# A change to a kernel

A Trainium2 kernel in Tile. Each change is traced through the code before it is run; then its result is given, and at the end why.

## The inputs

From the reference program:

~~~python
D_MODEL = 1024
BATCH = 1
SEQ = 256
DEPTH = 2
HEAD_DIM = 64
MOBA_HEADS = D_MODEL // (2 * HEAD_DIM)
NSA_HEADS = D_MODEL // (2 * HEAD_DIM)
NSA_KV_GROUPS = 2
NSA_HPG = NSA_HEADS // NSA_KV_GROUPS
MOBA_BLOCK = 256
MOBA_TOPK = 3
CMP_LEN = 32
CMP_STRIDE = 16
SLC_BLOCK = 64
SLC_TOPN = 16
WINDOW = 512
Q_CHUNK = 128
RMS_EPS = 1e-6
NEG = -1e9
FORCE_BONUS = 1e4
MOBA_W = MOBA_HEADS * HEAD_DIM
NSA_W = NSA_HEADS * HEAD_DIM
KV_W = NSA_KV_GROUPS * HEAD_DIM
SPLITS = [MOBA_W] * 4 + [NSA_W] + [KV_W] * 6 + [3 * NSA_HEADS] + [NSA_W]
D_IN = sum(SPLITS)
kernel_name = "hybrid_moba_nsa_sandwich_adaln"
_drawn_inputs = setup_inputs
def setup_inputs(seed: int = 0) -> dict:
    key = jax.random.key(seed)
    ks = jax.random.split(key, 16)
    L, D, dh = DEPTH, D_MODEL, HEAD_DIM
    nrm = lambda k, shape, s: jax.random.normal(k, shape, jnp.float32) * s
    return {
        "x": nrm(ks[0], (BATCH, SEQ, D), 1.0),
        "c": nrm(ks[1], (BATCH, D), 1.0),
        "w_ada": nrm(ks[2], (L, D, 3 * D), D ** -0.5),
        "b_ada": nrm(ks[3], (L, 3 * D), 0.01),
        "g_pre": 1.0 + nrm(ks[4], (L, D), 0.1),
        "g_post": 1.0 + nrm(ks[5], (L, D), 0.1),
        "w_in": nrm(ks[6], (L, D, D_IN), D ** -0.5),
        "w_out": nrm(ks[7], (L, D, D), D ** -0.5),
        "pe_k": nrm(ks[8], (L, CMP_LEN, dh), 0.1),
        "pe_v": nrm(ks[9], (L, CMP_LEN, dh), 0.1),
        "w_ck1": nrm(ks[10], (L, CMP_LEN * dh, dh), (CMP_LEN * dh) ** -0.5),
        "w_ck2": nrm(ks[11], (L, dh, dh), dh ** -0.5),
        "w_cv1": nrm(ks[12], (L, CMP_LEN * dh, dh), (CMP_LEN * dh) ** -0.5),
        "w_cv2": nrm(ks[13], (L, dh, dh), dh ** -0.5),
    }
def setup_inputs(seed=0):
    import zlib
    import numpy as np
    out = dict(_drawn_inputs(seed))
    spreads = {}
    factors = {'b_ada': 3.149, 'pe_k': 8.0}
    for name, (base, spread) in spreads.items():
        noise = np.random.default_rng([zlib.crc32(name.encode()), seed]).standard_normal(out[name].shape)
        drawn = base * np.exp(spread * noise) if base else spread * noise
        out[name] = __import__('jax').numpy.asarray(drawn.astype(out[name].dtype))
    for name, factor in factors.items():
        out[name] = (out[name] * factor).astype(out[name].dtype)
    return out
~~~

## The kernel

This version passes the check below. Parts that the changes do not touch are left out, as marked.

~~~python
import numpy as np
import concourse.bacc as bacc
import concourse.bass as bass
import concourse.tile as tile
from concourse import mybir
from concourse.bass_utils import run_bass_kernel_spmd
from concourse.masks import make_identity
F32 = mybir.dt.float32
F32R = mybir.dt.float32r
BF16 = mybir.dt.bfloat16
AF = mybir.ActivationFunctionType
OP = mybir.AluOpType
AX = mybir.AxisListType
PSUM = bass.MemoryType.PSUM
P = 128
S = 256
D = 1024
NT = S // P
KK = D // P
HD = 64
NH = 8
NG = 2
NBLK = 4
T_PAD = 16
# ... lines 25 to 28 left out
SLOPES = [2.0 ** (-(h + 1)) for h in range(NH)]
O_QM, O_KM, O_VM, O_ZM = 0, 512, 1024, 1536
O_QN = 2048
O_KC, O_VC, O_KS, O_VS, O_KW, O_VW = 2560, 2688, 2816, 2944, 3072, 3200
O_GL = 3328
O_ZN = 3352
D_IN = 3864
UNIT = 1024
STAGES = [(0, 1), (1, 1), (2, 2), (4, 2), (6, 2)]
HIGH_ENGINE = (1, 2, 2, 1, 1)
# ... lines 39 to 51 stand in the diff
    def __init__(self, tc, ins, out):
        self.tc = tc
        self.nc = tc.nc
        self.I = ins
        self.out = out
        self.depth = ins["w_ada"].shape[0]
# ... lines 58 to 64 stand in the diff
        self.n += 1
        return f"{base}_{self.n}"
    def tl(self, pool, shape, tag, dtype=F32, bufs=None):
        kw = {} if bufs is None else {"bufs": bufs}
        return pool.tile(shape, dtype, name=self.nm(tag), tag=tag, **kw)
    def constants(self):
        nc = self.nc
        cp = self.cp
        self.ident = cp.tile([P, P], F32, name="ident")
        make_identity(nc, self.ident)
        self.ones = cp.tile([P, 32], F32, name="ones")
        nc.vector.memset(self.ones, 1.0)
# ... lines 77 to 99 left out
        for qt in range(NT):
# ... lines 101 to 130 left out
        pc = self.tl(self.ps, [P, 512], "tr", bufs=2)
# ... lines 132 to 139 left out
    def load_mod_rows(self, l):
        self.rows = self.tl(self.mp, [40, P], "modrows")
        for n, a, b in (("b_ada", 0, 24), ("g_pre", 24, 32), ("g_post", 32, 40)):
            self.nc.sync.dma_start(self.rows[a:b, :],
                                   self.I[n][l].rearrange("(k p) -> k p", p=P))
    def mod_rows(self, bank=("tr", 2)):
        nc = self.nc
        pt = self.tl(self.ps, [P, 512], bank[0], bufs=bank[1])
        nc.tensor.transpose(pt[:, :40], self.rows, self.ident[:40, :40])
        mc = self.tl(self.mp, [P, 40], "modb", bufs=2)
        nc.vector.tensor_copy(mc, pt[:, :40])
        nc.vector.tensor_scalar_add(mc[:, 8:16], mc[:, 8:16], 1.0)
        self.mb = mc
        self.mod = self.tl(self.mp, [P, 24], "mod", bufs=2)
    def ada_loads(self, l, spec, slots=None):
        wv = self.I["w_ada"][l].rearrange("(k p) c -> p k c", p=P)
        nk = UNIT // (spec[0][2] * P)
        units = []
        for u in range(KK // nk):
            for part, k0, n in spec:
                if slots:
                    raw = slots[len(units)].rearrange("p (k c) -> p k c", k=nk)
                else:
                    raw = self.tl(self.rp, [P, nk, n * P], "raw")
                c0 = part * D + k0 * P
                self.nc.sync.dma_start(raw, wv[:, u * nk:(u + 1) * nk, c0:c0 + n * P])
                units.append(raw)
        return units
    def ada_on_pe(self, pm, spec, i, raw, done=0):
        n = spec[0][2]
        nk = UNIT // (n * P)
        turns = 4 // (n * len(spec))
        first = done // len(spec) * nk
        u, part = divmod(i, len(spec))
        for j in range(nk):
            k = u * nk + j
            for c in range(n):
                r = part * n + c if turns == 1 else part + 2 * (k % 2)
                self.nc.tensor.matmul(pm[32 * r:32 * r + 32, :P], self.csz[:, k, :],
                                      raw[:, j, c * P:(c + 1) * P],
                                      start=first <= k < first + turns,
                                      stop=k >= KK - turns and not done)
    def ada_on_dve(self, spec, units):
        nc = self.nc
        w = spec[0][2] * P
        nk = UNIT // w
        acc = self.tl(self.wp, [P, 512], "acc", bufs=2)
        for i, raw in enumerate(units):
            out = acc[:, (i % len(spec)) * w:(i % len(spec) + 1) * w]
            for j in range(nk):
                k = (i // len(spec)) * nk + j
                if k == 0:
                    nc.vector.tensor_scalar_mul(out, raw[:, j], self.cs[:, k:k + 1])
                else:
                    nc.vector.scalar_tensor_tensor(
                        out=out, in0=raw[:, j], scalar=self.cs[:, k:k + 1], in1=out,
                        op0=OP.mult, op1=OP.add)
        return acc
    def ada_sum(self, pm, acc, start=True):
        for j in range(4):
# ... lines 200 to 213 stand in the diff
        m = self.mod.rearrange("p (a k) -> p a k", k=KK)[box]
        at = lambda c: cols[:, c:c + parts * n].rearrange("p (a k) -> p a k", k=n)
        nc.vector.tensor_add(m, at(0), self.mb[:, :24].rearrange("p (a k) -> p a k", k=KK)[box])
        if n * parts < 4:
            nc.vector.tensor_add(m, m, at(2))
        for part, k0, n in spec:
            if part:
                c = part * 8 + k0
# ... lines 222 to 236 stand in the diff
            self.nc.tensor.matmul(pw[:, :P], self.ident, self.ident, start=True, stop=True)
    def gate_rows(self):
        nc = self.nc
        pt = self.tl(self.ps, [P, 512], "tr", bufs=2)
        nc.tensor.transpose(pt[:KK, :P], self.mod[:, 16:24], self.ident)
        row = self.tl(self.mp, [KK, P], "grow")
        nc.scalar.copy(row, pt[:KK, :P])
        dr = self.dp.tile([KK, P], F32, name=self.nm("gdram"), tag="gdram")
        nc.sync.dma_start(dr, row)
        G = self.tl(self.mp, [P, D], "modG")
        nc.sync.dma_start(G, dr.rearrange("k p -> (k p)").unsqueeze(0).broadcast_to([P, D]))
        return G
# ... lines 249 to 257 left out
    def xhat_square(self, t, pool, tag):
        h = self.tl(pool, [P, D], tag)
        ssq = self.tl(self.sp, [P, 2], "ssq")
        for half in range(2):
            cs = slice(half * 512, (half + 1) * 512)
            self.square(h[:, cs], self.x[t][:, cs], ssq[:, half:half + 1])
        return h, ssq
# ... lines 265 to 269 left out
    def hnorm(self, t):
# ... lines 271 to 274 left out
        ts = slice(t * P, (t + 1) * P)
# ... lines 276 to 293 left out
        raw = self.tl(self.rp, [P, UNIT], "raw")
# ... lines 295 to 301 left out
    def split_hi(self, unit, tags=None, eng=None):
        raw, nk, n = unit
        hi = self.tl(self.mp if tags else self.hp, [P, UNIT], tags[0] if tags else "hi", F32R)
# ... lines 305 to 309 left out
    def split_lo(self, unit, hi, tags=None):
        raw, nk, n = unit
        lo = self.tl(self.mp if tags else self.hp, [P, UNIT], tags[1] if tags else "lo", F32R)
# ... lines 313 to 315 left out
    def split(self, unit, tags=None):
        return self.split_lo(unit, self.split_hi(unit, tags), tags)
    def load_split(self, pieces, nk, n, tags=None):
        return self.split(self.load(pieces, nk, n), tags)
    def weights(self, w, cols, tags=()):
        n = sum(b - a for a, b in cols)
        step = UNIT // n
        wv = w.rearrange("(k p) c -> p k c", p=P)
        parts = []
        for k0 in range(0, KK, step):
            nk = min(step, KK - k0)
            hv, lv = self.load_split([wv[:, k0:k0 + nk, a:b] for a, b in cols], nk, n,
                                     tags[k0 // step] if k0 // step < len(tags) else None)
            parts += [(hv[:, j], lv[:, j]) for j in range(nk)]
        return parts
    def mm3(self, out, aH, aL, bH, bL, first, last):
        nc = self.nc
        nc.tensor.matmul(out, aL, bH, start=first, stop=False)
        nc.tensor.matmul(out, aH, bL, start=False, stop=False)
        nc.tensor.matmul(out, aH, bH, start=False, stop=last)
    def tok_mm(self, t, parts, evac):
        n = parts[0][0].shape[-1]
        pj = self.tl(self.ps, [P, 512], "pj", bufs=3)
        ts = slice(t * P, (t + 1) * P)
        for k in range(KK):
# ... lines 341 to 360 stand in the diff
        for i, n in enumerate(("pe_k", "pe_v")):
            nc.sync.dma_start(pe[16 * i:16 * i + 16, :],
                              self.I[n][l].rearrange("(m r) d -> m (r d)", r=2))
        ppe = self.tl(self.ps, [P, 512], "tr", bufs=2)
        nc.tensor.transpose(ppe[:, :32], pe, self.ident[:32, :32])
        R = self.cmpR = self.tl(self.mp, [P, 2, 8, 34], "cmpR")
        for i in range(2):
            src = pj[:, i * S:(i + 1) * S].rearrange("p (a m r) -> p a m r", m=8, r=2)
            for g in range(NG):
                for r in range(2):
                    o = R[r * HD:(r + 1) * HD, i, :, g * 16:(g + 1) * 16].rearrange("p m a -> p a m")
                    s = src[g * HD:(g + 1) * HD, :, :, r]
                    if (g + r) % 2:
                        nc.scalar.copy(o, s)
                    else:
# ... lines 376 to 382 stand in the diff
        w1v = []
        for n in ("w_ck1", "w_cv1"):
# ... lines 385 to 391 stand in the diff
        ph = self.tl(self.ps, [P, 512], "sc", bufs=2)
        for m in range(16):
            for i in range(2):
                nc.tensor.matmul(ph[i * HD:(i + 1) * HD, :33], w1v[i][:, m, :],
                                 R[:, i, m % 8, m // 8:m // 8 + 33],
                                 start=(m == 0), stop=(m == 15))
        hid = self.tl(sp, [P, 32], "hid", bufs=1)
        pb = self.tl(sp, [P, 1], "pbias", bufs=1)
        nc.vector.tensor_copy(pb, ph[:, 32:33])
        nc.vector.tensor_scalar_add(hid, ph[:, :32], pb)
        u = self.tl(sp, [P, 32], "gu", bufs=1)
        nc.vector.tensor_mul(u, hid, hid)
        nc.vector.tensor_scalar(u, u, 0.044715, 1.0, op0=OP.mult, op1=OP.add)
        nc.vector.tensor_mul(u, u, hid)
        nc.scalar.activation(u, u, AF.Tanh, scale=0.7978845608028654)
# ... lines 407 to 415 stand in the diff
        nc.vector.tensor_copy(self.kbd[0:HD, :, 0:16],
                              pk[0:HD, :32].rearrange("p (g t) -> p g t", g=NG))
        nc.vector.tensor_copy(self.kbd[HD:P, :, 16:32],
                              pk[HD:P, :32].rearrange("p (g t) -> p g t", g=NG))
# ... lines 420 to 442 stand in the diff
        nc.vector.tensor_reduce(mx, s, axis=AX.X, op=OP.max)
        nc.vector.tensor_tensor(s, s, mx.unsqueeze(2).broadcast_to([P, n, T_PAD]), op=OP.subtract)
        nc.scalar.activation(sv, sv, AF.Exp)
        sm = self.tl(self.sp, [P, n], "csm", bufs=1)
        nc.vector.tensor_reduce(sm, s, axis=AX.X, op=OP.add)
        nc.vector.reciprocal(sm, sm)
        nc.vector.tensor_mul(sm, sm, self.valid.rearrange("p q h -> p (q h)"))
        nc.vector.tensor_mul(sm.rearrange("p (q h) -> p q h", q=NT),
# ... lines 451 to 456 stand in the diff
                                sv[:, qt * P:(qt + 1) * P], self.ident)
        self.pct = self.tl(self.mp, [P, S], "pct")
        nc.scalar.copy(self.pct, pt[:, :S])
    def softmax(self, sc, h, spans, w):
        nc = self.nc
        n = len(spans)
        s = self.tl(self.wp, [P, 512], "S")
        mn = self.tl(self.sp, [P, n], "mn")
        sm = self.tl(self.sp, [P, n], "sm")
        for i, (a, b) in enumerate(spans):
            nc.vector.tensor_tensor_reduce(
                out=s[:, a:b], in0=sc[:, a:b], in1=self.bias[:, h, S - (b - a):S],
                scale=-1.0, scalar=3.0e38, op0=OP.add, op1=OP.min, accum_out=mn[:, i:i + 1])
            nc.scalar.activation(s[:, a:b], s[:, a:b], AF.Exp, bias=mn[:, i:i + 1], scale=-1.0,
                                 accum_out=sm[:, i:i + 1])
        nc.vector.reciprocal(sm, sm)
# ... lines 473 to 541 stand in the diff
                o = av[j * HD:(j + 1) * HD, :]
                vc = slice(h * HD, (h + 1) * HD)
                if kt == 0:
                    nc.tensor.matmul(o[:, :S], self.vm[:, 0, vc], pts[j][:, :S],
                                     start=True, stop=False)
                else:
                    nc.tensor.matmul(o[:, P:S], self.vm[:, 1, vc], pts[j][:, S:],
                                     start=False, stop=True)
        self.gate_out(av, b)
    def gate_out(self, av, blk):
        nc = self.nc
        y = self.tl(self.mp, [P, S], "ytmp", bufs=1)
        nc.vector.scalar_tensor_tensor(out=y, in0=av[:, :S], scalar=0.5,
                                       in1=self.z[blk // 4][:, blk % 4, :],
                                       op0=OP.mult, op1=OP.mult)
        nc.scalar.copy(self.yH[:, blk, :], y)
        nc.vector.tensor_sub(self.yL[:, blk, :], y, self.yH[:, blk, :].bitcast(F32))
    def out_weights(self, l, i):
        w = self.I["w_out"][l].rearrange("(k p) c -> p k c", p=P)
        k0 = (4, 0)[i]
        for c in range(4):
# ... lines 563 to 588 stand in the diff
        y = self.tl(self.tp, [P, D], "wide")
        part = None
        for i, (cs, po) in enumerate(pos):
            ssq = self.tl(self.sp, [P, 1], f"ssq{i}")
            junk = self.tl(self.wp, [P, 512], "S")
            self.square(junk[:, :po.shape[-1]], po, ssq)
            if i == len(pos) - 1:
                r = self.rstd(part, ssq)
            elif i:
# ... lines 598 to 607 left out
    def ev_a(self, t, pj):
# ... lines 609 to 613 left out
    def ev_v(self, a, b):
        return lambda t, pj: self.nc.scalar.copy(self.vm[:, t, a:b], pj)
    def ev_k(self, pj):
        nc = self.nc
        self.kH = self.tl(self.tp, [P, NG, 2, S], "wide", F32R)
        self.kL = self.tl(self.tp, [P, NG, 2, S], "wide", F32R)
# ... lines 620 to 645 left out
    def ev_q(self, dst, i, scale=0.125):
        return lambda pj: self.nc.scalar.activation(
            dst[:, 2 * i:2 * i + 2].rearrange("p b q -> p (b q)"), pj, AF.Copy, scale=scale)
    def ev_z(self, side, i):
        nc = self.nc
        def f(pj):
            o = self.z[side][:, 2 * i:2 * i + 2].rearrange("p b q -> p (b q)")
            nc.scalar.activation(o, pj, AF.Tanh, scale=0.5)
            nc.vector.scalar_tensor_tensor(out=o, in0=o, scalar=1.0, in1=pj,
                                           op0=OP.add, op1=OP.mult)
        return f
    def start_layer(self):
        self.hH = self.tl(self.mp, [P, KK, S], "hH", F32R)
        self.hL = self.tl(self.mp, [P, KK, S], "hL", F32R)
        self.vsw = self.tl(self.mp, [P, NT, 256], "vsw")
        self.gate = self.tl(self.mp, [P, NT, 24], "gate")
    def alloc_q(self):
        self.qn = self.tl(self.mp, [P, NBLK, S], "modG")
        self.qs = [self.tl(self.mp, [P, NBLK, S], f"qs{j}", F32R) for j in range(2)]
    COLS_A = [(O_VS, O_VS + 128), (O_VW, O_GL + 24)]
    VM0 = 232
    COLS_A0 = COLS_A + [(O_VM, O_VM + VM0)]
    COLS_C = [(O_KC, O_KC + 256)]
    COLS_K = [(O_KS, O_KS + 128), (O_KW, O_KW + 128)]
    def first_layer_start(self):
# ... lines 671 to 675 left out
        spec = [[(0, k, n), (1, k, n)] for k, n in STAGES]
        def loads(s):
            k, n = STAGES[s]
            slots = []
            while len(slots) < 2 * n:
                tag, m = tags.pop(0)
                t = self.tl(self.mp, [P, m, UNIT], tag)
                slots += [t[:, i] for i in range(m)]
            ada = self.ada_loads(l, spec[s], slots)
            ks = slice(k, k + n)
            cols = [self.COLS_A0, [(O_KC, O_KS + 128), (O_KW, O_KW + 128)],
                    [(O_QN, O_QN + 512)], [(O_ZN, O_ZN + 256)]]
            return ada, [self.load([wv[:, ks, a:b] for a, b in c], n, sum(b - a for a, b in c))
                         for c in cols]
        self.load_mod_rows(0)
        ua, uw = loads(0)
        self.warm(WARM[0])
# ... lines 693 to 699 stand in the diff
        pm = self.tl(self.ps, [P, 512], "av", bufs=1)
        def xt(t, q):
            pt = self.tl(self.ps, [P, 512], "tr", bufs=2)
            for j in range(4):
                k = q * 4 + j
                nc.tensor.transpose(pt[:, j * P:(j + 1) * P], xh[t][:, k * P:(k + 1) * P],
                                    self.ident)
            o = xT[q][:, :, t * P:(t + 1) * P]
            pv = pt.rearrange("p (j c) -> p j c", j=4)
            if q:
                nc.scalar.copy(o, pv)
# ... lines 711 to 730 left out
        def project_cols(ks, w, b):
            dst = banks[b // 2]
            w = w[1 + b // 4]
            bs = slice(b % 4 * P, (b % 4 + 1) * P)
# ... lines 735 to 738 left out
        for s, (k0, n) in enumerate(STAGES):
# ... lines 740 to 749 left out
            if s + 1 < len(STAGES):
                ua, uw = loads(s + 1)
                on_dve = ON_VECTOR[s]
                if on_dve:
                    acc = self.ada_on_dve(spec[s + 1], ua[:on_dve])
# ... lines 755 to 759 left out
            for b in range(10):
                if s + 1 < len(STAGES):
                    if b == 0:
                        pm = self.tl(self.ps, [P, 512], "tr", bufs=2)
# ... lines 764 to 766 left out
                    if ADA_AT[s][1] == b:
                        if on_dve:
                            self.ada_sum(pm, acc, False)
                        ev = self.ada_rows(pm)
                    if ADA_AT[s][2] == b:
                        self.ada_cols(spec[s + 1], ev)
                project_cols(ks, w, b)
        return pA, pC, pK, pQ, banks[4]
    def first_layer_rest(self, pA, pC, pK, pQ, pZ):
        nc = self.nc
        self.tables()
        for t in range(NT):
            self.ev_a(t, pA[t][:, :280])
            nc.scalar.copy(self.vm[:, t, :self.VM0], pA[t][:, 280:])
        self.ev_k(pK)
        self.compress_in(0, pC)
        self.alloc_q()
# ... lines 784 to 885 stand in the diff
            self.constants()
            self.load_x_c()
# ... lines 888 to 896 stand in the diff
    for name in NAMES:
        a = np.ascontiguousarray(inputs[name])
        key = f"in_{name}_dram"
        arrays[key] = a
        aps[name] = nc.dram_tensor(key, a.shape, mybir.dt.from_np(a.dtype),
                                   kind="ExternalInput").ap()
    out = nc.dram_tensor("out_0_dram", tuple(inputs["x"].shape), F32,
                         kind="ExternalOutput").ap()
# ... lines 905 to 908 left out
~~~

## The check

Each version is built for the chip and then run in the instruction-level simulator with its race detector on. The run must end, and the outputs must be finite and agree with the reference within bounds. A version can fail by a data race, a semaphore race, a deadlock, NaN or inf, wrong values, a read of memory that it has not written, or a refusal by the build. The simulator fills memory that was never written with NaN and refuses most reads of bytes that still belong to an earlier tile. Tile gives a tile its slot at its first write; tiles of one tag take their slots in the order in which the code first writes them, while other ready work may be reordered; a deadlock over slots is found when the kernel is built. The race detector takes semaphore waits and drains, with what follows from them, as order. Queue order serves between TensorE's matmuls and transposes, except in the row-tile case below; on another engine it does not order a compute instruction's write after an earlier compute instruction's read, whatever the distance. It also counts as data races, when nothing orders them, two engines on one PSUM bank and 32-partition quadrant, reads included; two matmuls from different row tiles of one tiling mode into one bank and quadrant; and two Pool instructions in which different Q7 cores both read or both write the same 16 partitions, the cores being counted from each operand's start partition. A wait on an engine's compute instruction covers its earlier compute instructions. Most reads of SBUF or PSUM bytes last written under another tensor's name are refused, padding included.

## Change 1, to the kernel above

~~~diff
--- before.py
+++ after.py
@@ -39,13 +39,21 @@
 ON_VECTOR = (0, 0, 2, 2)
 ADA_AT = [((1, 1), 2, 3), ((0, 0, 2, 2), 2, 3), ((6, 6), 6, 6), ((2, 5), 5, 6)]
 WARM = (1, 13, 6)
-PLAN = """
-0zn1 0cmp0 0cmp1 0vm0 0nsa0 0nsa3 0km0 0km1 0nsa2 0nsa1 0zm0 0wo0 0gate0 0qm0 0gate1 0gate2
-0qm1 0moba1 0next0 0next1:p 0moba0:s 0zm1:d 0next2 0moba2 0moba3:v 0next3 0wo1 0next4 0out0
-0post0 1h0 0out1 0post1 1V00:d 1h1 1V10 0na 1A0 1V01:d 1C:d 1V11 1A1 1K:d 1Q0 1Q1 1cmp0
-1cmp1 1zn1 1nsa2 1zn0 1nsa0:s 1qm0 1nsa1:t 1qm1 1gate0 1km1:d 1km0 1zm0 1nsa3:v 1moba0:tv
-1moba1:tv 1gate1 1zm1 1moba2 1moba3:s 1gate2 1wo0 1wo1 1out0 1post0 1out1 1post1
-""".split()
+PLANS = ["""
+c0 nS00 zn1.0 nS01 c1 g0 zn1.1 nT00 c2 nS10 vm.0 nT01 c3 vm.1 nS11 km0.0 c4 nT10 nS20 km0.1 nV0 g1
+nT11 qm0.0 nS21 nV1 G qm0.1 nT20 nS30 zm0.0 nT21 nS31 zm0.1 nV2 x0 x1 km1.0 nT30 mS0 km1.1 nT31 x2
+qm1.0 nV3 mT0 mS1 qm1.1 mV0 x3 zm1.0 mT1 mS2 zm1.1 mV1 x4 out0.0 out0.1 mT2 mS3 out1.0 mV2 out1.1
+mT3 out1.2 mV3 out0.2 out0.3 post0
+out1.3 out1.4 out1.5 post1
+""", """
+h0 A.0 V0.0 V1.0 h1 A.1 V0.1 V1.1 K.0 K.1 Q0.0 Q0.1 nS00 C.0 nS01 C.1 nT00 Q1.0 c0 nT01 Q1.1 c1
+nS10 zn0.0 c2 nS11 zn0.1 c3 qm0.0 nT10 c4 qm0.1 nV0 nS20 km0.0 nT11 nS21 km0.1 nV1 g0 nT20 zn1.0
+nT21 nS30 zn1.1 nV2 g1 nS31 zm0.0 nT30 mS0 zm0.1 nT31 G qm1.0 nV3 mT0 mS1 qm1.1 mV0 km1.0 mT1
+km1.1 mV1 mS2 zm1.0 mS3 zm1.1 mT2 out0.0 out0.1 mV2 mT3 out1.0 out1.1 mV3 out1.2 out0.2 out0.3 post0
+out1.3 out1.4 out1.5 post1
+"""]
+AHEAD = 4
+ON_DVE = {"1V0", "1V1"}
 NAMES = ["x", "c", "w_ada", "b_ada", "g_pre", "g_post", "w_in", "w_out",
          "pe_k", "pe_v", "w_ck1", "w_ck2", "w_cv1", "w_cv2"]
 class Trunk:
@@ -58,7 +66,8 @@
         self.n = 0
         self.how = ""
         self.used = set()
-        self.parts, self.pv, self.z = {}, {}, [None, None]
+        self.parts, self.z = {}, [None, None]
+        self.w, self.acc, self.prob, self.pts, self.po = {}, {}, {}, {}, {}
     def pool(self, name, bufs=1, **kw):
         return self.stack.enter_context(self.tc.tile_pool(name=name, bufs=bufs, **kw))
     def nm(self, base):
@@ -200,14 +209,15 @@
             self.nc.tensor.matmul(pm[32 * j:32 * j + 32, :P], self.ones,
                                   acc[:, j * P:(j + 1) * P], start=start, stop=True)
     def ada_rows(self, pm):
-        ev = self.tl(self.wp, [P, P], "accr", bufs=2)
+        ev = self.tl(self.wp, [P, P], "accr", bufs=1)
         self.nc.scalar.copy(ev, pm[:, :P])
         return ev
     def ada_cols(self, spec, ev):
-        nc = self.nc
         pc = self.tl(self.ps, [P, 512], "tr", bufs=2)
-        nc.tensor.transpose(pc[:, :P], ev, self.ident)
-        cols = pc[:, :P].rearrange("p (j r) -> p j r", r=32)[:, :, 0]
+        self.nc.tensor.transpose(pc[:, :P], ev, self.ident)
+        self.ada_mod(spec, pc[:, :P].rearrange("p (j r) -> p j r", r=32)[:, :, 0])
+    def ada_mod(self, spec, cols):
+        nc = self.nc
         part, k0, n = spec[0]
         parts = len(spec)
         box = (slice(None), slice(part, part + parts), slice(k0, k0 + n))
@@ -222,15 +232,15 @@
                 gc = 24 + 8 * (part - 1) + k0
                 nc.vector.tensor_mul(self.mod[:, c:c + n], self.mod[:, c:c + n],
                                      self.mb[:, gc:gc + n])
-    def ada(self, l, spec, on_pe):
-        units = self.ada_loads(l, spec)
-        pm = self.tl(self.ps, [P, 512], "tr", bufs=2)
-        if on_pe:
-            for i, raw in enumerate(units):
-                self.ada_on_pe(pm, spec, i, raw)
-        else:
-            self.ada_sum(pm, self.ada_on_dve(spec, units))
-        self.ada_cols(spec, self.ada_rows(pm))
+    def ada_start(self, l, spec):
+        self.acc[spec[0]] = self.ada_on_dve(spec, self.ada_loads(l, spec))
+    def ada_end(self, spec):
+        acc = self.acc.pop(spec[0])
+        pc = self.tl(self.ps, [P, 512], "tr", bufs=2)
+        for j in range(4):
+            self.nc.tensor.matmul(pc[:, j:j + 1], acc[:, j * P:(j + 1) * P], self.ones[:, 0:1],
+                                  start=True, stop=True)
+        self.ada_mod(spec, pc[:, :4])
     def warm(self, n):
         pw = self.tl(self.ps, [P, 512], "av", bufs=1)
         for _ in range(n):
@@ -341,20 +351,16 @@
             hv, lv = parts[k]
             self.mm3(pj[:, :n], self.hH[:, k, ts], self.hL[:, k, ts], hv, lv, k == 0, k == KK - 1)
         evac(t, pj[:, :n])
-    def col_chunk(self, l, cols, evac, t=None):
-        if t in (None, 0):
-            self.chunk = (self.weights(self.I["w_in"][l], cols),
-                          self.tl(self.ps, [P, 512], "pj", bufs=3))
-        parts, pj = self.chunk
-        lo, hi = (0, S) if t is None else (t * P, (t + 1) * P)
-        for b in range(2):
-            bs = slice(b * P, (b + 1) * P)
-            for k in range(KK):
-                hv, lv = parts[k]
-                self.mm3(pj[:, b * S + lo:b * S + hi], hv[:, bs], lv[:, bs],
-                         self.hH[:, k, lo:hi], self.hL[:, k, lo:hi], k == 0, k == KK - 1)
-        if hi == S:
-            evac(pj)
+    def col_piece(self, parts, b, evac):
+        if b == 0:
+            self.pj = self.tl(self.ps, [P, 512], "pj", bufs=3)
+        bs = slice(b * P, (b + 1) * P)
+        for k in range(KK):
+            hv, lv = parts[k]
+            self.mm3(self.pj[:, b * S:(b + 1) * S], hv[:, bs], lv[:, bs],
+                     self.hH[:, k], self.hL[:, k], k == 0, k == KK - 1)
+        if b == 1:
+            evac(self.pj)
     def compress_in(self, l, pj):
         nc = self.nc
         pe = self.tl(self.mp, [2 * 16, P], "pe")
@@ -376,7 +382,7 @@
                         nc.vector.tensor_copy(o, s)
             nc.vector.tensor_copy(R[:, i, :, 32:34].rearrange("p m c -> p c m"),
                                   ppe[:, i * 16:i * 16 + 16].rearrange("p (c m) -> p c m", c=2))
-    def compress_out(self, l):
+    def cmp0(self, l):
         nc = self.nc
         sp = self.sp
         R = self.cmpR
@@ -385,7 +391,7 @@
             w1 = self.tl(self.rp, [P, 16, HD], "raw")
             nc.sync.dma_start(w1, self.I[n][l].rearrange("(m p) c -> p m c", p=P))
             w1v.append(w1)
-        w2 = self.tl(self.mp, [P, P], "w2")
+        w2 = self.w2 = self.tl(self.mp, [P, P], "w2")
         nc.sync.dma_start(w2[0:HD, 0:HD], self.I["w_ck2"][l])
         nc.sync.dma_start(w2[0:HD, HD:P], self.I["w_ck2"][l])
         nc.sync.dma_start(w2[HD:P, 0:HD], self.I["w_cv2"][l])
@@ -407,9 +413,13 @@
         nc.vector.tensor_scalar(u, u, 1.0, 0.5, op0=OP.add, op1=OP.mult)
         gel = self.tl(sp, [P, NG, 16], "gelu", bufs=1)
         nc.vector.tensor_mul(gel.rearrange("p g t -> p (g t)"), u, hid)
-        grep = self.tl(sp, [P, NG, 4, 16], "gelr", bufs=1)
+        self.gel = gel
+        grep = self.grep = self.tl(sp, [P, NG, 4, 16], "gelr", bufs=1)
         for g in range(NG):
             nc.vector.tensor_copy(grep[HD:P, g], gel[HD:P, g:g + 1, :].broadcast_to([HD, 4, 16]))
+    def cmp1(self):
+        nc = self.nc
+        w2, gel, grep = self.w2, self.gel, self.grep
         pk = self.tl(self.ps, [P, 512], "tr", bufs=2)
         nc.tensor.matmul(pk[:, :32], w2[0:HD, :], gel[0:HD].rearrange("p g t -> p (g t)"),
                          start=True, stop=True)
@@ -420,23 +430,26 @@
         pv = self.tl(self.ps, [P, 512], "tr", bufs=2)
         nc.tensor.matmul(pv[:, :HD], grep[HD:P].rearrange("p g j t -> p (g j t)"),
                          w2[HD:P, 0:HD], start=True, stop=True)
-        self.vx = self.tl(self.mp, [P, NH, HD], "vx")
+        self.vx = self.tl(self.mp, [P, NH, HD], "cmpR")
         nc.vector.tensor_tensor(
             self.vx, pv[:, :HD].unsqueeze(1).broadcast_to([P, NH, HD]),
             self.hmask.unsqueeze(2).broadcast_to([P, NH, HD]), op=OP.mult)
-    def cmp_attn(self):
+    def cmp2(self):
         nc = self.nc
         pt = self.tl(self.ps, [P, 512], "tr", bufs=2)
         for b in range(NBLK):
             nc.tensor.matmul(pt[b * 32:b * 32 + 32, :S], self.kbd[:, b // 2, :],
                              self.qn[:, b, :], start=True, stop=True)
-        st = self.tl(self.wp, [P, 512], "S")
-        nc.scalar.copy(st[:, :S], pt[:, :S])
+        self.cst = self.tl(self.wp, [P, S], "S")
+        nc.scalar.copy(self.cst, pt[:, :S])
+    def cmp3(self):
+        nc = self.nc
+        st = self.cst
         sc = self.tl(self.ps, [P, 512], "sc", bufs=2)
         for qt in range(NT):
             nc.tensor.transpose(sc[:, qt * P:(qt + 1) * P], st[:, qt * P:(qt + 1) * P], self.ident)
         n = NT * NH
-        s = self.tl(self.wp, [P, n, T_PAD], "S")
+        s = self.cpr = self.tl(self.wp, [P, n, T_PAD], "S")
         sv = s.rearrange("p n t -> p (n t)")
         nc.vector.tensor_add(sv, sc[:, :n * T_PAD], self.cbias.rearrange("p q h t -> p (q h t)"))
         mx = self.tl(self.sp, [P, n], "cmx", bufs=1)
@@ -451,6 +464,9 @@
                              sm.rearrange("p (q h) -> p q h", q=NT),
                              self.gate.rearrange("p q (h i) -> p q h i", i=3)[:, :, :, 0])
         nc.vector.tensor_mul(s, s, sm.unsqueeze(2).broadcast_to([P, n, T_PAD]))
+    def cmp4(self):
+        nc = self.nc
+        sv = self.cpr.rearrange("p n t -> p (n t)")
         pt = self.tl(self.ps, [P, 512], "tr", bufs=2)
         for qt in range(NT):
             nc.tensor.transpose(pt[:, qt * P:(qt + 1) * P],
@@ -473,69 +489,75 @@
         if w is not None:
             nc.vector.tensor_mul(sm, sm, w)
         for i, (a, b) in enumerate(spans):
-            if b - a > P and "v" not in self.how or "s" in self.how:
+            if b - a > P:
                 nc.scalar.activation(s[:, a:b], s[:, a:b], AF.Copy, scale=sm[:, i:i + 1])
             else:
                 nc.vector.tensor_scalar_mul(s[:, a:b], s[:, a:b], sm[:, i:i + 1])
         return s
-    def transposed(self, blocks, alt):
+    def transposed(self, blocks):
         nc = self.nc
         pt = self.tl(self.ps, [P, 512], "tr", bufs=2)
         for i, blk in enumerate(blocks):
             nc.tensor.transpose(pt[:, i * P:(i + 1) * P], blk, self.ident)
         ps = self.tl(self.pp, [P, 3 * P], "PT")
-        if alt and "t" in self.how:
-            nc.vector.tensor_copy(ps, pt[:, :3 * P])
-        else:
-            nc.scalar.copy(ps, pt[:, :3 * P])
+        nc.scalar.copy(ps, pt[:, :3 * P])
         return ps
-    def nsa_block(self, b):
+    def nsa_scores(self, b, j):
+        nc = self.nc
+        g, h = b // 2, 2 * b + j
+        self.prob[b, j] = []
+        for qt in range(NT):
+            nk = (qt + 1) * P
+            sc = self.tl(self.ps, [P, 512], "sc", bufs=2)
+            o = sc[:, :2 * nk].rearrange("p (i k) -> p i k", i=2)
+            q = self.qs[j][:, b, qt * P:(qt + 1) * P]
+            nc.tensor.matmul(o, q, self.kL[:, g, :, :nk], start=True, stop=False)
+            nc.tensor.matmul(o, q, self.kH[:, g, :, :nk], start=False, stop=True)
+            self.prob[b, j].append(self.softmax(sc, h, [(0, nk), (nk, 2 * nk)],
+                                                self.gate[:, qt, 3 * h + 1:3 * h + 3]))
+    def nsa_turn(self, b, j):
+        s0, s1 = self.prob.pop((b, j))
+        self.pts[b, j] = [self.transposed([s0[:, i * P:(i + 1) * P], s1[:, i * S:i * S + P],
+                                           s1[:, i * S + P:(i + 1) * S]]) for i in range(2)]
+    def nsa_values(self, b):
         nc = self.nc
         g = b // 2
+        pts = [self.pts.pop((b, j)) for j in range(2)]
         av = self.tl(self.ps, [P, 512], "av", bufs=1)
-        pts = []
+        o = [av[j * HD:(j + 1) * HD, :] for j in range(2)]
         for j in range(2):
-            h = 2 * b + j
-            s01 = []
-            for qt in range(NT):
-                nk = (qt + 1) * P
-                sc = self.tl(self.ps, [P, 512], "sc", bufs=2)
-                o = sc[:, :2 * nk].rearrange("p (i k) -> p i k", i=2)
-                q = self.qs[j][:, b, qt * P:(qt + 1) * P]
-                nc.tensor.matmul(o, q, self.kL[:, g, :, :nk], start=True, stop=False)
-                nc.tensor.matmul(o, q, self.kH[:, g, :, :nk], start=False, stop=True)
-                s01.append(self.softmax(sc, h, [(0, nk), (nk, 2 * nk)],
-                                        self.gate[:, qt, 3 * h + 1:3 * h + 3]))
-            pts.append([self.transposed([s01[0][:, i * P:(i + 1) * P],
-                                         s01[1][:, i * S:i * S + P],
-                                         s01[1][:, i * S + P:(i + 1) * S]], i)
-                        for i in range(2)])
+            nc.tensor.matmul(o[j][:, :S], self.vx[:, 2 * b + j, :], self.pct,
+                             start=True, stop=False)
+        for kt in range(2):
+            for i in range(2):
+                vc = slice(i * P + g * HD, i * P + (g + 1) * HD)
+                for j in range(2):
+                    if kt == 0:
+                        nc.tensor.matmul(o[j][:, :S], self.vsw[:, 0, vc], pts[j][i][:, :S],
+                                         start=False, stop=False)
+                    else:
+                        nc.tensor.matmul(o[j][:, P:S], self.vsw[:, 1, vc], pts[j][i][:, S:],
+                                         start=False, stop=(i == 1))
+        self.gate_out(av, 4 + b)
+    def moba_scores(self, b):
+        nc = self.nc
+        rows = [slice(j * HD, (j + 1) * HD) for j in range(2)]
+        sc = [self.tl(self.ps, [P, 512], "sc", bufs=2) for _ in range(2)]
         for j in range(2):
-            h = 2 * b + j
-            nc.tensor.matmul(av[j * HD:(j + 1) * HD, :S], self.vx[:, h, :], self.pct,
-                             start=True, stop=False)
-        for i in range(2):
-            for j in range(2):
-                o = av[j * HD:(j + 1) * HD, :]
-                vc = slice(i * P + g * HD, i * P + (g + 1) * HD)
-                nc.tensor.matmul(o[:, :S], self.vsw[:, 0, vc], pts[j][i][:, :S],
-                                 start=False, stop=False)
-                nc.tensor.matmul(o[:, P:S], self.vsw[:, 1, vc], pts[j][i][:, S:],
-                                 start=False, stop=(i == 1))
-        self.gate_out(av, 4 + b)
-    def moba_block(self, b):
-        nc = self.nc
+            nc.tensor.matmul(sc[j][:, 0:P], self.qm[rows[j], b, 0:P], self.km[rows[j], b, 0:P],
+                             start=True, stop=True)
+        for j in range(2):
+            nc.tensor.matmul(sc[j][:, P:3 * P], self.qm[rows[j], b, P:S], self.km[rows[j], b, :],
+                             start=True, stop=True)
+        self.prob[b] = [self.softmax(sc[j], 2 * b + j, [(0, P), (P, 3 * P)], None)
+                        for j in range(2)]
+    def moba_turn(self, b):
+        self.pts[b] = [self.transposed([s[:, i * P:(i + 1) * P] for i in range(3)])
+                       for s in self.prob.pop(b)]
+    def moba_values(self, b):
+        nc = self.nc
+        pts = self.pts.pop(b)
         av = self.tl(self.ps, [P, 512], "av", bufs=1)
-        pts = []
-        for j in range(2):
-            rows = slice(j * HD, (j + 1) * HD)
-            sc = self.tl(self.ps, [P, 512], "sc", bufs=2)
-            nc.tensor.matmul(sc[:, 0:P], self.qm[rows, b, 0:P], self.km[rows, b, 0:P],
-                             start=True, stop=True)
-            nc.tensor.matmul(sc[:, P:3 * P], self.qm[rows, b, P:S], self.km[rows, b, :],
-                             start=True, stop=True)
-            s = self.softmax(sc, 2 * b + j, [(0, P), (P, 3 * P)], None)
-            pts.append(self.transposed([s[:, i * P:(i + 1) * P] for i in range(3)], j))
         for kt in range(2):
             for j in range(2):
                 h = 2 * b + j
@@ -563,26 +585,25 @@
             hv, lv = self.load_split([w[:, k0:k0 + 4, c * 256:c * 256 + 256]], 4, 256)
             for j in range(4):
                 self.parts[c, k0 + j] = (hv[:, j], lv[:, j])
-    def out_mm(self, t):
+    OUT = (((0, 512, (4, 5, 6, 7)), (512, D, (4, 5, 6, 7)),
+            (0, 512, (0, 1, 2, 3)), (512, D, (0, 1, 2, 3))),
+           ((0, 512, (4, 5, 6, 7)), (512, 768, (4, 5, 6, 7)), (768, D, (4, 5, 6, 7)),
+            (0, 512, (0, 1, 2, 3)), (512, 768, (0, 1, 2, 3)), (768, D, (0, 1, 2, 3))))
+    def out_piece(self, t, i):
+        a, b, ks = self.OUT[t][i]
         ts = slice(t * P, (t + 1) * P)
-        ks = ((4, 5, 6, 7), (0, 1, 2, 3))
-        if t:
-            cuts = [(0, 512), (512, 768), (768, D)]
-            order = [(i, k4) for i in range(len(cuts)) for k4 in ks]
-        else:
-            cuts = [(0, 512), (512, D)]
-            order = [(i, k4) for k4 in ks for i in range(len(cuts))]
-        pos = [self.tl(self.ps, [P, 512], tag, bufs=n)
-               for tag, n in (("pj", 3), ("pj", 3), ("sc", 2))[:len(cuts)]]
-        for i, k4 in order:
-            a, b = cuts[i]
+        if ks[0] == 4:
+            tag, n = ("sc", 2) if t and i else ("pj", 3)
+            self.po[t, a] = self.tl(self.ps, [P, 512], tag, bufs=n)
+        po = self.po[t, a]
+        for k in ks:
             for c in range(a // 256, b // 256):
-                for k in k4:
-                    hv, lv = self.parts[c, k]
-                    self.mm3(pos[i][:, c * 256 - a:c * 256 - a + 256], self.yH[:, k, ts],
-                             self.yL[:, k, ts], hv, lv, k == 4 and c * 256 == a,
-                             k == 3 and c * 256 + 256 == b)
-        return [(slice(a, b), po[:, :b - a]) for (a, b), po in zip(cuts, pos)]
+                hv, lv = self.parts[c, k]
+                self.mm3(po[:, c * 256 - a:c * 256 - a + 256], self.yH[:, k, ts],
+                         self.yL[:, k, ts], hv, lv, k == 4 and c * 256 == a,
+                         k == 3 and c * 256 + 256 == b)
+    def pos(self, t):
+        return [(slice(a, b), self.po[t, a][:, :b - a]) for a, b, ks in self.OUT[t] if ks[0] == 4]
     def post(self, l, t, pos, G):
         nc = self.nc
         ts = slice(t * P, (t + 1) * P)
@@ -693,7 +714,7 @@
         self.silu_c()
         self.warm(WARM[1])
         xT = [self.tl(self.tp, [P, 4, S], "wide") for _ in range(2)]
-        sq = [self.xhat_square(t, self.mp, ("z", "modG")[t]) for t in range(NT)]
+        sq = [self.xhat_square(t, self.mp, ("z1", "modG")[t]) for t in range(NT)]
         xh = [self.xhat_scale(t, h, self.rstd(ssq[:, 0:1], ssq[:, 1:2]))
               for t, (h, ssq) in enumerate(sq)]
         self.start_layer()
@@ -784,102 +805,136 @@
         for i in range(2):
             self.ev_qn(i)(pQ[i])
         self.first("zn", 0)
-        self.z[1] = self.tl(self.mp, [P, 4, S], "z")
+        self.z[1] = self.tl(self.mp, [P, 4, S], "z1")
         self.ev_z(1, 0)(pZ)
-    def chunk_qm(self, l, i):
-        self.col_chunk(l, [(O_QM + 256 * i, O_QM + 256 * i + 256)], self.ev_q(self.qm, i))
-    def chunk_km(self, l, i):
-        self.col_chunk(l, [(O_KM + 256 * i, O_KM + 256 * i + 256)], self.ev_q(self.km, i, 1.0))
-    def chunk_z(self, l, side, i):
-        o = (O_ZM, O_ZN)[side] + 256 * i
-        self.col_chunk(l, [(o, o + 256)], self.ev_z(side, i))
-    def vm_parts(self, l, a, b):
-        return self.weights(self.I["w_in"][l], [(O_VM + a, O_VM + b)])
     def first(self, name, l):
         fresh = (name, l) not in self.used
         self.used.add((name, l))
         return fresh
-    def step(self, token):
-        l, (name, _, how) = int(token[0]), token[1:].partition(":")
-        kind, i = name.rstrip("0123456789"), name.lstrip("abcdefghijklmnopqrstuvwxyzACKQV")
-        i = int(i or 0)
-        self.how = how
-        if kind == "zn":
-            if self.first("zn", l):
-                self.z[1] = self.tl(self.mp, [P, 4, S], "z")
-            self.chunk_z(l, 1, i)
-        elif kind == "zm":
-            if self.first("zm", l):
-                self.z[0] = self.tl(self.mp, [P, 4, S], "z")
-            self.chunk_z(l, 0, i)
-        elif kind == "vm":
-            p = self.vm_parts(l, self.VM0, 512)
-            for t in range(NT):
-                self.tok_mm(t, p, self.ev_v(self.VM0, 512))
-        elif kind in ("qm", "km"):
+    def load_chunk(self, l, c):
+        self.how = "d" if f"{l}{c}" in ON_DVE else ""
+        w = self.I["w_in"][l]
+        i = int(c[-1]) if c[-1].isdigit() else 0
+        o = {"qm": O_QM, "km": O_KM, "zm": O_ZM, "zn": O_ZN, "Q0": O_QN, "Q1": O_QN,
+             "V0": O_VM, "V1": O_VM}.get(c[:2])
+        if c == "vm":
+            self.w[c] = self.weights(w, [(O_VM + self.VM0, O_VM + 512)])
+        elif c == "A":
+            self.w[c] = self.weights(w, self.COLS_A, (("qm", "km"), ("qs0", "qs1")))
+        elif c in ("C", "K"):
+            self.w[c] = self.weights(w, self.COLS_C if c == "C" else self.COLS_K)
+        elif c[:3] == "out":
+            self.out_weights(l, i)
+        else:
+            self.w[c] = self.weights(w, [(o + 256 * i, o + 256 * i + 256)])
+        self.how = ""
+    def piece(self, l, c, i):
+        if c[:3] == "out":
+            return self.out_piece(int(c[3]), i)
+        n = int(c[-1]) if c[-1].isdigit() else 0
+        w = self.w[c]
+        if c == "vm":
+            self.tok_mm(i, w, self.ev_v(self.VM0, 512))
+        elif c == "A":
+            self.tok_mm(i, w, self.ev_a)
+        elif c[0] == "V":
+            if self.first("vm", l):
+                self.vm = self.tl(self.mp, [P, NT, 512], "vm")
+            self.tok_mm(i, w, self.ev_v(256 * n, 256 * n + 256))
+        elif c[:2] in ("zn", "zm"):
+            side = c[1] == "n"
+            if self.first(c[:2], l):
+                self.z[side] = self.tl(self.mp, [P, 4, S], f"z{side:d}")
+            self.col_piece(w, i, self.ev_z(side, n))
+        elif c[:2] in ("qm", "km"):
             if self.first("qm", l):
                 self.qm = self.tl(self.mp, [P, NBLK, S], "qm")
                 self.km = self.tl(self.mp, [P, NBLK, S], "km")
-            (self.chunk_qm if kind == "qm" else self.chunk_km)(l, i)
-        elif kind == "cmp":
-            (self.cmp_attn if i else lambda: self.compress_out(l))()
-        elif kind in ("nsa", "moba"):
+            ev = self.ev_q(self.qm, n) if c[0] == "q" else self.ev_q(self.km, n, 1.0)
+            self.col_piece(w, i, ev)
+        elif c == "C":
+            self.col_piece(w, i, lambda pj: self.compress_in(l, pj))
+        elif c == "K":
+            self.col_piece(w, i, self.ev_k)
+        else:
+            if self.first("qs", l):
+                self.alloc_q()
+            self.col_piece(w, i, self.ev_qn(n))
+    def step(self, l, token):
+        kind, i = token.rstrip("0123456789"), token.lstrip("abcdefghijklmnopqrstuvwxyzGSTV")
+        n = [int(d) for d in i]
+        if kind == "c":
+            (lambda: self.cmp0(l), self.cmp1, self.cmp2, self.cmp3, self.cmp4)[n[0]]()
+        elif kind in ("nS", "nT", "nV", "mS", "mT", "mV"):
             if self.first("y", l):
                 self.yH = self.tl(self.mp, [P, KK, S], "yH", F32R)
                 self.yL = self.tl(self.mp, [P, KK, S], "yL", F32R)
-            (self.nsa_block if kind == "nsa" else self.moba_block)(i)
-        elif kind == "gate":
-            if i < 2:
-                self.ada(l, [(2, 4 * i, 4)], "p" in how)
+            {"nS": self.nsa_scores, "nT": self.nsa_turn, "nV": self.nsa_values,
+             "mS": self.moba_scores, "mT": self.moba_turn, "mV": self.moba_values}[kind](*n)
+        elif kind == "g":
+            self.ada_end(self.spec(token))
+        elif kind == "x" and n[0] == 0:
+            self.mod_rows()
+        elif kind == "x":
+            self.ada_end(self.spec(token))
+        elif kind == "G":
+            self.G = self.gate_rows()
+        elif kind == "post":
+            self.post(l, n[0], self.pos(n[0]), self.G)
+        elif kind == "h":
+            if n[0] == 0:
+                self.start_layer()
+            self.hnorm(n[0])
+    def spec(self, token):
+        i = int(token[1:])
+        return [(2, 4 * i, 4)] if token[0] == "g" else [((i - 1) // 2, 4 * ((i - 1) % 2), 4)]
+    def plan(self):
+        steps = [(l, t) for l, p in enumerate(PLANS) for t in p.split()]
+        pieces = [i for i, (_, t) in enumerate(steps) if "." in t]
+        loads = {}
+        seen = set()
+        for at, i in enumerate(pieces):
+            l, t = steps[i]
+            c = t.split(".")[0]
+            if c == "out1":
+                c = "out0"
+            if c == "out0":
+                c = "out0" if int(t.split(".")[1]) < (2, 3)[int(t[3])] else "out1"
+            if (l, c) not in seen:
+                seen.add((l, c))
+                loads.setdefault(pieces[max(0, at - AHEAD)], []).append((l, c))
+        adas = [i for i, (_, t) in enumerate(steps) if t[0] in "gx" and t != "x0"]
+        for at, i in enumerate(adas):
+            before = adas[at - 1] + 1 if at else 0
+            loads.setdefault(before, []).append(steps[i])
+        rows = [i for i, (_, t) in enumerate(steps) if t == "x0"][0]
+        loads.setdefault(rows - 20, []).append((0, "rows"))
+        return steps, loads
+    def after_start(self):
+        steps, loads = self.plan()
+        for i, (l, t) in enumerate(steps):
+            for ll, c in loads.get(i, ()):
+                if c == "rows":
+                    self.load_mod_rows(1)
+                elif c[0] in "gx":
+                    self.ada_start(ll + (c[0] == "x"), self.spec(c))
+                else:
+                    self.load_chunk(ll, c)
+            if "." in t:
+                c, p = t.split(".")
+                self.piece(l, c, int(p))
             else:
-                self.G = self.gate_rows()
-        elif kind == "next":
-            if i == 0:
-                self.load_mod_rows(l + 1)
-                self.mod_rows()
-            else:
-                self.ada(l + 1, [((i - 1) // 2, 4 * ((i - 1) % 2), 4)], "p" in how)
-        elif kind == "wo":
-            self.out_weights(l, i)
-        elif kind == "na":
-            self.next_a = self.weights(self.I["w_in"][l + 1], self.COLS_A,
-                                       (("qm", "km"), ("qs0", "qs1")))
-        elif kind == "out":
-            self.pos = self.out_mm(i)
-        elif kind == "post":
-            self.post(l, i, self.pos, self.G)
-        elif kind == "h":
-            if i == 0:
-                self.start_layer()
-            self.hnorm(i)
-        elif kind == "A":
-            self.tok_mm(i, self.next_a, self.ev_a)
-        elif kind == "V":
-            i, t = divmod(i, 10)
-            if self.first("vm", l):
-                self.vm = self.tl(self.mp, [P, NT, 512], "vm")
-            if t == 0:
-                self.pv[i] = self.vm_parts(l, 256 * i, 256 * i + 256)
-            self.tok_mm(t, self.pv[i], self.ev_v(256 * i, 256 * i + 256))
-        elif kind == "C":
-            self.col_chunk(l, self.COLS_C, lambda pj: self.compress_in(l, pj),
-                           i if name[1:] else None)
-        elif kind == "K":
-            self.col_chunk(l, self.COLS_K, self.ev_k)
-        elif kind == "Q":
-            if self.first("qs", l):
-                self.alloc_q()
-            self.col_chunk(l, [(O_QN + 256 * i, O_QN + 256 * i + 256)], self.ev_qn(i))
+                self.step(l, t)
     def run(self):
         from contextlib import ExitStack
         with ExitStack() as self.stack:
             self.cp = self.pool("const")
-            self.rp = self.pool("raw", bufs=8)
+            self.rp = self.pool("raw", bufs=5)
             self.hp = self.pool("split", bufs=8)
             self.mp = self.pool("main", bufs=1)
             self.tp = self.pool("wide", bufs=2)
-            self.wp = self.pool("work", bufs=3)
-            self.pp = self.pool("probT", bufs=3)
+            self.wp = self.pool("work", bufs=6)
+            self.pp = self.pool("probT", bufs=6)
             self.sp = self.pool("small", bufs=4)
             self.dp = self.pool("dram", bufs=2, space=bass.MemoryType.DRAM)
             self.ps = self.pool("psum", bufs=1, space=PSUM)
@@ -888,9 +943,9 @@
             self.vm = self.tl(self.mp, [P, NT, 512], "vm")
             with self.tc.manual_schedule():
                 started = self.first_layer_start()
-            self.first_layer_rest(*started)
-            for token in PLAN:
-                self.step(token)
+            with self.tc.manual_schedule(engines={mybir.EngineType.PE}):
+                self.first_layer_rest(*started)
+                self.after_start()
 def kernel(**inputs):
     nc = bacc.Bacc("TRN2", target_bir_lowering=False, num_devices=1)
     arrays, aps = {}, {}
~~~

### Trace

1. The diff, hunk by hunk.
- PLAN becomes two PLANS, with AHEAD = 4 and ON_DVE.
- `__init__` gains the dicts w, acc, prob, pts and po.
- `accr` goes from 2 bufs to 1, and `ada_cols` is divided into itself and `ada_mod`.
- `ada` becomes `ada_start` and `ada_end`; the latter does four one-column matmuls into a "tr" bank.
- `col_chunk` becomes `col_piece`, which keeps `self.pj` between its halves.
- `compress_out` and `cmp_attn` become cmp0 to cmp4. vx moves to tag "cmpR", and cst is [P, 256] in tag "S".
- The nsa and moba blocks become scores, turn and values. `out_mm` becomes `out_piece`.
- "z" becomes "z1" and "z0".
- raw goes 8 to 5, work 3 to 6, probT 3 to 6.
- PE is held in program order after the start.

2. Parsing. "nS01" gives kind nS, n=[0,1]; "G" gives n=[]; "c3" picks `self.cmp3`. `f"z{side:d}"` with True gives "z1". `t[0] in "gx"` matches no chunk name with a dot, and "rows" is tested first in `after_start`. In `plan`, out1.2 has 2 < 3 and maps to out0, while out0.2 maps to out1. That agrees with `OUT`, where those pieces use k 4..7 and k 0..3.

3. Are split slots (8 hi, 8 lo) exceeded by tiles whose readers stand later in the code? Plan 0 pieces: zn1 0,1; vm 2,3; km0 4,5; qm0 6,7; zm0 8,9; km1 10,11; qm1 12,13; zm1 14,15; out0.0 16.
- Before piece 0: zn1 2, vm 3 (step 1024//280 = 3), km0 2, total 7. Before piece 2: 3+2+2 = 7.
- Before piece 12: qm1 2, zm1 2, out0 4, total 8.
- out0.2 is piece 21, so out1 loads before 17: 4+4 = 8.

At the layer border A loads before out0.3: its first two units take tags qm/km and qs0/qs1, the third takes hi/lo, so 4+1. V0 makes 7 before out1.3. V1 comes before out1.4, where out1.3 has let c=0 and c=1 go: 2+1+2+2 = 7. K before V1.0: 7. Q0 before V0.1, after A.1: 2+2+2+2 = 8. C and Q1: 6 each. Plan 1's out0 comes before km1.0: 2+2+4 = 8. The limit is met and never passed.

4. Borrowed tags. A's split into "qm" and "km" waits for mS3, which stands before out1.0. The "qs0"/"qs1" readers end at nS31. A.1 precedes Q0.0 (`alloc_q`) and qm0.0, so these tiles leave in time.

5. "S", 6 slots, plan 0: nS00 2, nS01 4, nT00 2, c2 3, nS10 5, nT01 3, c3 swaps cst for cpr and stays at 3, nS11 5, c4 4, nT10 2, nS20 4. From there it moves between 2 and 4. Plan 1: nS11 brings 5, and mS2 plus mS3 bring 4. At c3 the transposes read cst before cpr is written. "PT", 6 slots: nT00, nT01 and nT10 make 6, nV0 leaves 2, nT11 4, nV1 0. Plan 1 gives the same peak, with nV0 before nT11. Both fit.

6. PSUM: pj 3, tr 2, sc 2, av 1 = 8 banks. `self.pj` lives from b=0 to b=1; between C.0 and C.1 only nS01 runs, on sc. The out pieces hold pj, pj, pj, then sc, sc for out1.1 and out1.2. mS3 and its softmax readers stand before both, and mT3 takes tr. post0 frees two pj and post1 the rest. Nothing asks for a ninth bank.

7. Could an interleaved group lose its has_written bits? In `out_piece` only `k == 4 and c * 256 == a` starts; by the Trainium skill's PSUM page that clears the whole bank, so c=1 overwrites its clear columns. Later pieces never start. In `col_piece` the b=1 start finds b=0 complete, and only bits are cleared. `nsa_values` starts with vx on each 64-row half, in different quadrants, and all else adds. The kt swap changes the order of sums only.

8. Row tiles: `moba_scores` issues j=0 on rows 0..63 and j=1 on rows 64..127, close together. Could they meet in one bank? `sc = [self.tl(...) for _ in range(2)]` gives each j its own bank, and reuse waits for the softmax readers. That answers the conflict.

9. `ada_end`: acc block j transposed times a ones column gives 128 sums in pc[:, j]. For n=4 and one part, `at(0)` is cols 0:4, the same k order as acc, and no `at(2)` is added. All operands are F32 in SBUF, output in PSUM. The four starts hit finished columns. Each acc starts only after the previous ada's end (`adas[at - 1] + 1`), so keys and slots do not clash. x tokens pass l+1; layer 1's g0 carries ll = 1.

10. mod and mb: plan 0 runs g0, g1, G, then x0 rebinds both, then x1..x4, all before h0. The rows load stands 20 steps before x0. G takes "modG" after c2, qn's last reader. Layer 1's qn comes at Q0.0, after both posts.

11. Is vx in "cmpR" safe? cmp0's ph matmuls read R; cmp1 writes vx later. Layer 0's nV3 reads vx before layer 1's C.1 writes R. kbd is rewritten in layer 1's cmp1, a write tracked against cmp2's reads. w2, gel and grep are all written in cmp0.

12. Data before use. nV0 follows c4. zn1.1 precedes nV2, zm0.1 precedes mV0, zm1.1 precedes mV2. km1.1 and qm1.1 precede mS2 in both plans; vm.1 precedes mV0. Plan 1 has zn0.1 before nV0, Q1.1 before c2, K.1 and Q0.1 before nS00, and h1 before A.1. mV3 precedes out0.2, and nV3 precedes out0.0. hH is reallocated at h0, after zm1.1. wide holds kH and kL until nS31, and y comes only in post.

13. Space per partition: raw −12288, S +6144, accr −512, PT +4608, extra z +4096, vx −2048 = 0 bytes on the printed tags. Unprinted tags in work would add to it.

14. raw at 5 slots. `ada_loads` after the start takes 4, read at once; cmp0 takes 2. In `first_layer_start` each stage takes 4, and `loads(s + 1)` stands before the projections. Whether the lo halves of stage s are formed before it is in left-out lines 740 to 749 and 755 to 759. Were they after it, the DMA queue would wait, while their reads of raw would not need the new raws; how manual scheduling treats that is not shown. The tags of lines 671 to 675 are also left out.

15. `accr` at 1: each stage calls `ada_rows`, then `ada_cols` before the next stage's `ada_rows`, so one suffices.

16. Weighing: no printed line gives a fault. The riskiest new access is the V1 split into slots of out1's weights, covered by out1.3 standing before the load at out1.4. The residual risk is a slot deadlock from raw at 5 in the first layer, or space in unprinted tags. The forecast is a pass.

Verdict before the run: it passes the check (chance of passing: 75 in 100).

### Result

The version passed the check. It also gave the right result on a Trainium2 chip.

## Why change 1 passed

A near version deadlocked:

~~~text
DeadlockException: Deadlock detected!
Tile av_459_2414 (needed by I-2415, InstMatmult from kernel.py::567) is waiting for a slot of tag 'av' of pool 'psum' (bufs=1); all of that tag's slots are held by av_453_2376.
Tile hi_486_2550 (needed by I-2551, InstTensorCopy from kernel.py::318) is waiting for a slot of tag 'hi' of pool 'split' (bufs=8); all of that tag's slots are held by hi_426_2257, hi_429_2263, hi_432_2269, hi_435_2275, hi_468_2464, hi_477_2508, hi_480_2514, hi_483_2544.
[cut]
~~~

From that version to this one:

~~~diff
--- before.py
+++ after.py
@@ -47,8 +47,8 @@
 out1.3 out1.4 out1.5 post1
 """, """
-h0 A.0 V0.0 V1.0 h1 A.1 V0.1 V1.1 K.0 K.1 Q0.0 Q0.1 nS00 C.0 nS01 C.1 nT00 Q1.0 nT01 c0 nS10 Q1.1
-c1 nS11 zn0.0 c2 nT10 zn0.1 c3 nT11 nS20 qm0.0 c4 qm0.1 nV0 nS21 km0.0 nV1 nT20 nS30 km0.1 nT21 g0
-zn1.0 nS31 zn1.1 nV2 nT30 mS0 zm0.0 nT31 g1 zm0.1 nV3 mT0 mS1 G qm1.0 mV0 qm1.1 mT1 km1.0 mV1
-km1.1 mS2 zm1.0 mS3 zm1.1 mT2 out0.0 out0.1 mV2 mT3 out1.0 out1.1 mV3 out1.2 out0.2 out0.3 post0
+h0 A.0 V0.0 V1.0 h1 A.1 V0.1 V1.1 K.0 K.1 Q0.0 Q0.1 nS00 C.0 nS01 C.1 nT00 Q1.0 c0 nT01 Q1.1 c1
+nS10 zn0.0 c2 nS11 zn0.1 c3 qm0.0 nT10 c4 qm0.1 nV0 nS20 km0.0 nT11 nS21 km0.1 nV1 g0 nT20 zn1.0
+nT21 nS30 zn1.1 nV2 g1 nS31 zm0.0 nT30 mS0 zm0.1 nT31 G qm1.0 nV3 mT0 mS1 qm1.1 mV0 km1.0 mT1
+km1.1 mV1 mS2 zm1.0 mS3 zm1.1 mT2 out0.0 out0.1 mV2 mT3 out1.0 out1.1 mV3 out1.2 out0.2 out0.3 post0
 out1.3 out1.4 out1.5 post1
 """]
@@ -594,5 +594,5 @@
         ts = slice(t * P, (t + 1) * P)
         if ks[0] == 4:
-            tag, n = (("av", 1), ("sc", 2))[i - 1] if t and i else ("pj", 3)
+            tag, n = ("sc", 2) if t and i else ("pj", 3)
             self.po[t, a] = self.tl(self.ps, [P, 512], tag, bufs=n)
         po = self.po[t, a]
@@ -935,5 +935,5 @@
             self.tp = self.pool("wide", bufs=2)
             self.wp = self.pool("work", bufs=6)
-            self.pp = self.pool("probT", bufs=5)
+            self.pp = self.pool("probT", bufs=6)
             self.sp = self.pool("small", bufs=4)
             self.dp = self.pool("dram", bufs=2, space=bass.MemoryType.DRAM)
~~~

The easiest place to break was the output projection of tile 1, whose banks are taken before the last moba block is done. Both plans run out1.1 before mV3. A bank opened by `self.po[t, a] = self.tl(...)` stays held until post1 has read it, and its second half, out1.4, needs `yH` from mV3, since `ks` is then (0, 1, 2, 3).

The near version chose `(("av", 1), ("sc", 2))[i - 1]`, so out1.1 took the only "av" bank. `moba_values` then asks for "av" in mV3. PE keeps program order under `manual_schedule(engines={mybir.EngineType.PE})`, so mV3's matmul waits for a bank whose release stands behind it.

The message says this: av_459 waits and av_453 holds. The names fit layer 0: after av_453, mT3 makes four tiles and out1.2 one, so mV3's is 459. That pairing is likely; the message names no step. The "hi" wait is likely a consequence: out1's four splits cannot be freed, so V1's second finds all 8 slots held.

Here `tag, n = ("sc", 2) if t and i else ("pj", 3)` puts out1.1 and out1.2 on "sc", whose last score users, mS3's, stand earlier, and "av" stays free for mV3. The rule comes from the message and Tile's slot order.

The trace in hindsight. The forecast was right. Step 6 decided it, with the out pieces on "pj, pj, pj, then sc, sc" and mS3 before both; it counted "av 1" but never followed who holds that bank between out1.1 and mV3, the place where the near version locked. Step 16 ranked the V1 splits as the riskiest access; the "hi" line shows that those slots fill once out1.3 cannot run, while the first cause was "av".

Step 5 is false in "From there it moves between 2 and 4": in plan 0, mT0 takes the last two live "S" tiles before mS1, so the count reaches 0.

Steps 13 and 14 rested on unprinted tags and left-out lines; the pass settles the raw slots and the space.

To carry over. When blocks are cut into pieces and interleaved with PE in program order, follow each accumulator's PSUM tag from its first matmul to its last reader, and check that no step in between, on which that accumulator depends, needs a slot of the same tag while all of that tag's slots are held.
